# Attention scores moved to plain fp32 matmuls on single transposed blocks, with staggered start columns for the block slots and the hh/hl activations

A Trainium2 kernel in Tile, reviewed for correctness before it was run.

## The reference

~~~python
import math
import jax, jax.numpy as jnp
from jax import lax
import numpy as np
D_MODEL = 1024
BATCH = 1
SEQ = 256
DEPTH = 2
DEC_BATCH = 1
DEC_SEQ = 256
PAST_LEN = 128
A_HEADS = 8
A_HEAD_DIM = 64
B_GROUPS = ((128, 1), (512, 4), (2048, 16))
N_GROUPS = 3
B_HEADS = 8
B_HEAD_DIM = 64
X_HEADS = 4
X_HEAD_DIM = 64
N_MEM = 256
D_FF = 2816
CONV_WIDTH = 3
ROPE_THETA = 500000.0
Q_BLOCK = 128
BAND_BLOCK = 64
EPS = 1e-6
NEG_INF = -1e30
N_A_LAYERS = (DEPTH + 1) // 2
N_B_LAYERS = DEPTH // 2
X_WIDTH = X_HEADS * X_HEAD_DIM
A_IN = 4 * A_HEADS * A_HEAD_DIM + 2 * A_HEADS * A_HEAD_DIM + X_WIDTH
A_OUT = 2 * A_HEADS * A_HEAD_DIM + X_WIDTH
B_IN = 3 * N_GROUPS * B_HEADS * B_HEAD_DIM + X_WIDTH
B_OUT = B_HEADS * B_HEAD_DIM + X_WIDTH
kernel_name = 'hybrid_diff_dilated_memory_encoder'
def rms_norm(x, g):
    xf = x.astype(jnp.float32)
    y = xf * lax.rsqrt(jnp.mean(xf * xf, axis=-1, keepdims=True) + EPS)
    return (y * g.astype(jnp.float32)).astype(x.dtype)
def rope_tables(S, dh):
    rot = dh // 4
    half = rot // 2
    inv = ROPE_THETA ** (-(jnp.arange(half, dtype=jnp.float32) * 2.0 / rot))
    ang = jnp.arange(S, dtype=jnp.float32)[:, None] * inv[None, :]
    return jnp.cos(ang), jnp.sin(ang)
def apply_rope(t, cos, sin):
    half = cos.shape[-1]
    rot = 2 * half
    tf = t[..., :rot].astype(jnp.float32)
    t1, t2 = tf[..., :half], tf[..., half:]
    c = cos[None, :, None, :]
    s = sin[None, :, None, :]
    r = jnp.concatenate([t1 * c - t2 * s, t2 * c + t1 * s], axis=-1).astype(t.dtype)
    return jnp.concatenate([r, t[..., rot:]], axis=-1)
def diff_mixer(p, cos, sin, q_g, k_g, lam_p, subln_g, lam_init):
    B, S, _ = p.shape
    H, dh = A_HEADS, A_HEAD_DIM
    qk = p[..., :4 * H * dh].reshape(B, S, 4 * H, dh)
    q = apply_rope(rms_norm(qk[:, :, :2 * H], q_g), cos, sin)
    k = apply_rope(rms_norm(qk[:, :, 2 * H:], k_g), cos, sin)
    q = q.reshape(B, S, 2, H, dh).transpose(2, 0, 1, 3, 4)
    k = k.reshape(B, S, 2, H, dh).transpose(2, 0, 1, 3, 4)
    v = p[..., 4 * H * dh:].reshape(B, S, H, 2 * dh)
    lp = lam_p.astype(jnp.float32)
    lam = jnp.exp(jnp.sum(lp[0] * lp[1])) - jnp.exp(jnp.sum(lp[2] * lp[3])) + lam_init
    scale = 1.0 / math.sqrt(dh)
    nb = S // Q_BLOCK
    qb = q.reshape(2, B, nb, Q_BLOCK, H, dh).transpose(2, 0, 1, 3, 4, 5)
    def block(qblk):
        s = jnp.einsum('mbqhd,mbkhd->mbhqk', qblk, k).astype(jnp.float32) * scale
        pr = jax.nn.softmax(s, axis=-1)
        a = pr[0] - lam * pr[1]
        return jnp.einsum('bhqk,bkhe->bqhe', a.astype(v.dtype), v)
    o = lax.map(block, qb)
    o = o.transpose(1, 0, 2, 3, 4).reshape(B, S, H, 2 * dh)
    o = rms_norm(o, subln_g) * (1.0 - lam_init)
    return o.reshape(B, S, H * 2 * dh)
def dilated_group(q, k, v, dil, radius):
    B, S, H, dh = q.shape
    L = S // dil
    def to_res(t):
        return t.reshape(B, L, dil, H, dh).transpose(0, 2, 1, 3, 4).reshape(B * dil, L, H, dh)
    qr, kr, vr = to_res(q), to_res(k), to_res(v)
    bq = math.gcd(L, BAND_BLOCK)
    nb = L // bq
    W = bq + 2 * radius
    pad = ((0, 0), (radius, radius), (0, 0), (0, 0))
    kp = jnp.pad(kr, pad)
    vp = jnp.pad(vr, pad)
    idx = jnp.arange(nb)[:, None] * bq + jnp.arange(W)[None, :]
    kb = kp[:, idx]
    vb = vp[:, idx]
    qb = qr.reshape(B * dil, nb, bq, H, dh)
    s = jnp.einsum('bnqhd,bnkhd->bnhqk', qb, kb).astype(jnp.float32) * (1.0 / math.sqrt(dh))
    kpos = idx - radius
    qpos = jnp.arange(nb)[:, None] * bq + jnp.arange(bq)[None, :]
    rel = kpos[:, None, :] - qpos[:, :, None]
    valid = (jnp.abs(rel) <= radius) & (kpos[:, None, :] >= 0) & (kpos[:, None, :] < L)
    s = jnp.where(valid[None, :, None], s, NEG_INF)
    lse = jax.nn.logsumexp(s, axis=-1)
    pr = jnp.exp(s - lse[..., None])
    o = jnp.einsum('bnhqk,bnkhd->bnqhd', pr.astype(v.dtype), vb)
    o = o.reshape(B, dil, L, H, dh).transpose(0, 2, 1, 3, 4).reshape(B, S, H, dh)
    lse = lse.transpose(0, 1, 3, 2).reshape(B, dil, L, H).transpose(0, 2, 1, 3).reshape(B, S, H)
    return o, lse
def dilated_mixer(p, cos, sin, q_g, k_g):
    B, S, _ = p.shape
    G, H, dh = N_GROUPS, B_HEADS, B_HEAD_DIM
    n = G * H * dh
    q = p[..., :n].reshape(B, S, G, H, dh)
    k = p[..., n:2 * n].reshape(B, S, G, H, dh)
    v = p[..., 2 * n:].reshape(B, S, G, H, dh)
    outs, lses = [], []
    for g, (window, dil) in enumerate(B_GROUPS):
        qg = apply_rope(rms_norm(q[:, :, g], q_g[g]), cos, sin)
        kg = apply_rope(rms_norm(k[:, :, g], k_g[g]), cos, sin)
        o, lse = dilated_group(qg, kg, v[:, :, g], dil, (window // 2) // dil)
        outs.append(o)
        lses.append(lse)
    w = jax.nn.softmax(jnp.stack(lses, axis=0), axis=0)
    o = jnp.einsum('gbsh,gbshd->bshd', w.astype(p.dtype), jnp.stack(outs, axis=0))
    return o.reshape(B, S, H * dh)
def memory_attention(xq, mk, mv):
    s = jnp.einsum('bqhd,bkhd->bhqk', xq, mk).astype(jnp.float32) * (1.0 / math.sqrt(X_HEAD_DIM))
    pr = jax.nn.softmax(s, axis=-1)
    return jnp.einsum('bhqk,bkhd->bqhd', pr.astype(mv.dtype), mv)
def conv_ffn(h, w_up, conv_w, conv_b, w_down):
    u = h @ w_up
    up = jnp.pad(u, ((0, 0), (1, 1), (0, 0)))
    u = up[:, :-2] * conv_w[0] + up[:, 1:-1] * conv_w[1] + up[:, 2:] * conv_w[2] + conv_b
    a, b = u[..., :D_FF], u[..., D_FF:]
    return (jax.nn.silu(a) * b) @ w_down
def trunk(x, mem, norm_mix, norm_mem, w_mem_kv, xq_norm, xk_norm, a_w_in, a_w_out, a_q_norm, a_k_norm,
          a_lambda, a_subln, b_w_in, b_w_out, b_q_norm, b_k_norm, norm_ffn, w_up, conv_w, conv_b, w_down):
    B, S, _ = x.shape
    M = mem.shape[1]
    cos_a, sin_a = rope_tables(S, A_HEAD_DIM)
    cos_b, sin_b = rope_tables(S, B_HEAD_DIM)
    for i in range(DEPTH):
        j = i // 2
        h = rms_norm(x, norm_mix[i])
        kv = (rms_norm(mem, norm_mem[i]) @ w_mem_kv[i]).reshape(B, M, 2, X_HEADS, X_HEAD_DIM)
        mk = rms_norm(kv[:, :, 0], xk_norm[i])
        mv = kv[:, :, 1]
        if i % 2 == 0:
            p = h @ a_w_in[j]
            lam_init = 0.8 - 0.6 * math.exp(-0.3 * i)
            mixed = diff_mixer(p[..., :-X_WIDTH], cos_a, sin_a, a_q_norm[j], a_k_norm[j],
                               a_lambda[j], a_subln[j], lam_init)
            w_out = a_w_out[j]
        else:
            p = h @ b_w_in[j]
            mixed = dilated_mixer(p[..., :-X_WIDTH], cos_b, sin_b, b_q_norm[j], b_k_norm[j])
            w_out = b_w_out[j]
        xq = rms_norm(p[..., -X_WIDTH:].reshape(B, S, X_HEADS, X_HEAD_DIM), xq_norm[i])
        cross = memory_attention(xq, mk, mv).reshape(B, S, X_WIDTH)
        x = x + jnp.concatenate([mixed, cross], axis=-1) @ w_out
        x = x + conv_ffn(rms_norm(x, norm_ffn[i]), w_up[i], conv_w[i], conv_b[i], w_down[i])
    return x
def setup_inputs(seed: int = 0) -> dict:
    key = jax.random.key(seed)
    keys = iter(jax.random.split(key, 32))
    f32 = jnp.float32
    def nrm(shape, scale):
        return jax.random.normal(next(keys), shape, f32) * scale
    def gain(shape):
        return 1.0 + nrm(shape, 0.1)
    return {
        'x_prompt': nrm((BATCH, SEQ, D_MODEL), 1.0),
        'x_sample': nrm((DEC_BATCH, DEC_SEQ, D_MODEL), 1.0),
        'mem_prompt': nrm((BATCH, N_MEM, D_MODEL), 1.0),
        'mem_sample': nrm((DEC_BATCH, N_MEM, D_MODEL), 1.0),
        'norm_mix': gain((DEPTH, D_MODEL)),
        'norm_mem': gain((DEPTH, D_MODEL)),
        'w_mem_kv': nrm((DEPTH, D_MODEL, 2 * X_WIDTH), D_MODEL ** -0.5),
        'xq_norm': gain((DEPTH, X_HEAD_DIM)),
        'xk_norm': gain((DEPTH, X_HEAD_DIM)),
        'a_w_in': nrm((N_A_LAYERS, D_MODEL, A_IN), D_MODEL ** -0.5),
        'a_w_out': nrm((N_A_LAYERS, A_OUT, D_MODEL), A_OUT ** -0.5),
        'a_q_norm': gain((N_A_LAYERS, A_HEAD_DIM)),
        'a_k_norm': gain((N_A_LAYERS, A_HEAD_DIM)),
        'a_lambda': nrm((N_A_LAYERS, 4, A_HEAD_DIM), 0.1),
        'a_subln': gain((N_A_LAYERS, 2 * A_HEAD_DIM)),
        'b_w_in': nrm((N_B_LAYERS, D_MODEL, B_IN), D_MODEL ** -0.5),
        'b_w_out': nrm((N_B_LAYERS, B_OUT, D_MODEL), B_OUT ** -0.5),
        'b_q_norm': gain((N_B_LAYERS, N_GROUPS, B_HEAD_DIM)),
        'b_k_norm': gain((N_B_LAYERS, N_GROUPS, B_HEAD_DIM)),
        'norm_ffn': gain((DEPTH, D_MODEL)),
        'w_up': nrm((DEPTH, D_MODEL, 2 * D_FF), D_MODEL ** -0.5),
        'conv_w': jnp.array([0.0, 1.0, 0.0], f32)[None, :, None] + nrm((DEPTH, CONV_WIDTH, 2 * D_FF), 0.3),
        'conv_b': nrm((DEPTH, 2 * D_FF), 0.02),
        'w_down': nrm((DEPTH, D_FF, D_MODEL), D_FF ** -0.5),
    }
def reference(x_prompt, x_sample, mem_prompt, mem_sample, norm_mix, norm_mem, w_mem_kv, xq_norm, xk_norm,
              a_w_in, a_w_out, a_q_norm, a_k_norm, a_lambda, a_subln, b_w_in, b_w_out, b_q_norm, b_k_norm,
              norm_ffn, w_up, conv_w, conv_b, w_down):
    y_prompt = trunk(x_prompt, mem_prompt, norm_mix, norm_mem, w_mem_kv, xq_norm, xk_norm, a_w_in, a_w_out,
                     a_q_norm, a_k_norm, a_lambda, a_subln, b_w_in, b_w_out, b_q_norm, b_k_norm,
                     norm_ffn, w_up, conv_w, conv_b, w_down)
    y_sample = trunk(x_sample, mem_sample, norm_mix, norm_mem, w_mem_kv, xq_norm, xk_norm, a_w_in, a_w_out,
                     a_q_norm, a_k_norm, a_lambda, a_subln, b_w_in, b_w_out, b_q_norm, b_k_norm,
                     norm_ffn, w_up, conv_w, conv_b, w_down)
    return (y_prompt, y_sample)
_drawn_inputs = setup_inputs
def setup_inputs(seed=0):
    import zlib
    import numpy as np
    out = dict(_drawn_inputs(seed))
    spreads = {}
    factors = {'norm_mem': 5.725,
     'xq_norm': 8.0,
     'xk_norm': 8.0,
     'a_lambda': 4.591,
     'b_q_norm': 8.0,
     'b_k_norm': 7.567,
     'conv_b': 2.964}
    for name, (base, spread) in spreads.items():
        noise = np.random.default_rng([zlib.crc32(name.encode()), seed]).standard_normal(out[name].shape)
        drawn = base * np.exp(spread * noise) if base else spread * noise
        out[name] = __import__('jax').numpy.asarray(drawn.astype(out[name].dtype))
    for name, factor in factors.items():
        out[name] = (out[name] * factor).astype(out[name].dtype)
    return out
~~~

## The kernel before

This version passed the check below.

Parts that the change does not touch are left out, as marked.

~~~python
import heapq
import math
from collections import deque
from contextlib import ExitStack
import numpy as np
import concourse.bass as bass
import concourse.tile as tile
from concourse import mybir
from concourse._compat import with_exitstack
F32 = mybir.dt.float32
F32R = mybir.dt.float32r
BF16 = mybir.dt.bfloat16
AF = mybir.ActivationFunctionType
ALU = mybir.AluOpType
AX = mybir.AxisListType
D = 1024
KD = D // 128
NTOK = 512
NT = NTOK // 128
DFF = 2816
NFF = DFF // 128
FF_SPLIT = (10, 8, 4)
EPS = 1e-6
LAM_INIT = 0.8 - 0.6 * math.exp(0.0)
BIG = 1e30
QS = -0.125
N_BLK, N_W = 30, 6
X0_U, X1_U = 1, 3
FIRST = [(0, 0), (1, 0), (0, 1), (1, 1), (2, 0), (2, 1), (0, 2), (1, 2), (2, 2), (3, 0), (3, 1), (3, 2), (0, 3), (1, 3), (2, 3), (3, 3)]
X_AT = (1, 2, 3)
A_LAST = ("2", "3")
A_STEPS = [("M",), ("P", "q1", "k1"), ("P", "q2", "k2"), ("P", "v1", "q3"), ("P", "k3", "v2"), ("O", "0"), ("P", "v3"), ("O", "1"), ("O", "c")]
class Event:
    def __init__(self, sched):
        self.s, self.t, self.waiters, self.val = sched, None, [], None
    def set(self, t, val=None):
        self.t, self.val = t, val
        for g in self.waiters:
            self.s.push(max(self.s.now, t), g)
        self.waiters = []
class Sched:
    LAT = 0.2
    def __init__(self):
        self.now, self.heap, self.n = 0.0, [], 0
        self.free = {"PE": 0.0, "ACT": 0.0, "DVE": 0.0, "POOL": 0.0, "DMA": 0.0}
        self.live = 0
    def push(self, t, g):
# ... lines 48 to 52 left out
    def event(self):
        return Event(self)
    def op(self, eng, cost, lat=LAT):
        start = max(self.free[eng], self.now)
        self.free[eng] = start + cost
        return start + cost + lat
    def run(self):
        while self.heap:
            t, _, g = heapq.heappop(self.heap)
            self.now = max(self.now, t)
            try:
                y = next(g)
            except StopIteration:
                self.live -= 1
                continue
            if isinstance(y, Event):
                if y.t is None:
                    y.waiters.append(g)
                else:
                    self.push(max(self.now, y.t), g)
            else:
                self.push(max(self.now, y), g)
        assert self.live == 0, f"{self.live} parts never ran to their end"
class Slots:
    def __init__(self, sched, pool, name, n, shape):
        self.s, self.pool, self.name, self.shape = sched, pool, name, shape
        self.free = [(0.0, i) for i in range(n)]
        self.waiters = deque()
    def get(self, dt=F32):
        if self.free:
            j = min(range(len(self.free)), key=lambda i: self.free[i])
            t, i = self.free.pop(j)
            if t > self.s.now:
                yield t
        else:
            e = self.s.event()
            self.waiters.append(e)
            yield e
            i = e.val
        v = self.pool.tile(self.shape, dt, tag=f"{self.name}{i}", bufs=1, name=f"{self.name}{i}")
        return Slot(self, i, v)
    def put(self, i, t):
        if self.waiters:
            self.waiters.popleft().set(t, i)
        else:
            self.free.append((t, i))
class Lock:
    def __init__(self, sched):
        self.s, self.held, self.waiters = sched, False, deque()
    def get(self):
        if self.held:
            e = self.s.event()
            self.waiters.append(e)
            yield e
        self.held = True
    def put(self):
        if self.waiters:
            self.waiters.popleft().set(self.s.now)
        else:
            self.held = False
class Slot:
    def __init__(self, owner, i, v):
        self.owner, self.i, self.v = owner, i, v
    def done(self, t):
        self.owner.put(self.i, t)
def c_act(n, ptr=0, acc=0):
    return 0.095 + n / 1200 + 0.06 * ptr + 0.09 * acc
def c_dve(n, ptr=0, fast=False):
    return 0.07 + n / (1920 if fast else 960) + 0.06 * ptr
def c_pool(n):
    return 0.13 + n * 2.1 / 960
def c_mm(n, fp32=False):
    return n / 2400 * (4 if fp32 else 1) + 0.002
T_PE = 0.109
def unit_plan():
# ... lines 128 to 133 left out
    def out(name, row):
        for c in range(2):
            plan.append((name, 0, range(row // 128, row // 128 + 2), [cr(512 * c, 512)]))
    def ffn(layer):
        base = 0
        for j, n in enumerate(FF_SPLIT):
# ... lines 140 to 148 left out
            base += n
    def granules(name, layer, halves):
        for i in range(0, len(halves), 2):
            cols = sum(halves[i:i + 2], [])
# ... lines 153 to 165 left out
    def g_b(p, *blocks):
        return [cr(kind * 1536 + g * 512 + p * 128) for kind, g in blocks]
    def pair_b(p):
        h = [g_b(p, (0, 0), (0, 1)), g_b(p, (0, 2), (1, 0)), g_b(p, (1, 1), (1, 2)), g_b(p, (2, 0), (2, 1))]
        return h + ([[cr(4096 + p * 128, 256)]] if p % 2 == 0 else [])
    A_HALF = {"q": q_a, "k": k_a, "v": v_a}
    granules("a_w_in", 0, [[cr(3072, 256)], q_a(0), k_a(0), v_a(0)])
    for st in A_STEPS:
        if st[0] == "M":
            mem(0)
        elif st[0] == "P":
            granules("a_w_in", 0, [A_HALF[x](int(x2)) for x, x2 in st[1:]])
        else:
            out("a_w_out", {"0": 0, "1": 256, "2": 512, "3": 768, "c": 1024}[st[1]])
    for x in A_LAST:
        out("a_w_out", {"0": 0, "1": 256, "2": 512, "3": 768, "c": 1024}[x])
    ffn(0)
    granules("b_w_in", 0, [[cr(4608, 256)]] + sum((pair_b(p) for p in range(4)), []))
    out("b_w_out", 0)
    out("b_w_out", 512)
    out("b_w_out", 256)
    ffn(1)
    return plan
def packed_weights(inputs):
    plan = unit_plan()
    w = np.empty((len(plan), 128, 1024), np.float32)
    for u, (name, layer, rows, cols) in enumerate(plan):
        a = inputs[name][layer]
        dst = w[u].reshape(128, len(rows), 1024 // len(rows))
        for j, k in enumerate(rows):
            c = 0
            for lo, hi in cols:
                dst[:, j, c:c + hi - lo] = a[k * 128:k * 128 + 128, lo:hi]
                c += hi - lo
    return w
@with_exitstack
def trunk_kernel(ctx: ExitStack, tc: tile.TileContext, io: dict, out: bass.AP):
    nc = tc.nc
    S = Sched()
    ctx.enter_context(tc.manual_schedule())
    const = ctx.enter_context(tc.tile_pool(name="const", bufs=1))
    pool = ctx.enter_context(tc.tile_pool(name="pool", bufs=1))
    tail = ctx.enter_context(tc.tile_pool(name="tail", bufs=1))
    small = ctx.enter_context(tc.tile_pool(name="small", bufs=6))
    psum = ctx.enter_context(tc.tile_pool(name="psum", bufs=1, space=bass.MemoryType.PSUM))
    def slots(name, n, shape=(128, 512)):
        return Slots(S, pool, name, n, list(shape))
    blk = slots("blk", N_BLK)
    e_s = slots("e", 3)
    eT_s = slots("eT", 3)
    on_s = slots("on", 1)
    qn_s = slots("qn", 6)
    sq_s = slots("sq", 1)
    raw_s = slots("raw", 3, (128, 1024))
    wh_s = slots("wh", N_W, (128, 1024))
    wl_s = slots("wl", N_W, (128, 1024))
    def banks(name, n):
        return Slots(S, psum, name, n, [128, 512])
    acc_s = banks("acc", 3)
    sc_s = banks("sc", 2)
    tp_s = banks("tp", 2)
    o_s = banks("o", 1)
    def sm(n, name):
        return small.tile([128, n], F32, tag=f"{name}{n}", name=name)
    ident = const.tile([128, 128], F32, name="ident")
    perm_fwd = const.tile([128, 128], F32, name="perm_fwd")
    perm_bwd = const.tile([128, 128], F32, name="perm_bwd")
    gcols = const.tile([128, 12], F32, name="gcols")
    nlam = const.tile([128, 1], F32, name="nlam")
    mhalf = const.tile([128, 4], F32, name="mhalf")
    const.tile([128, 64], F32, name="spacer")
    X = const.tile([128, NT, D], F32, name="X")
# ... lines 238 to 243 left out
    mask = tail.tile([128, 2, 512], BF16, name="mask")
    subg = tail.tile([128, 128], F32, name="subg")
    convT = tail.tile([128, 2, 4, 2 * NFF], F32, name="convT")
    nc.vector.memset(mhalf, -0.5)
    gains = {}
    def load_gain(key, src):
        a = yield from blk.get()
        b = yield from blk.get()
        nc.sync.dma_start(a.v, src[0:512].partition_broadcast(128))
        nc.sync.dma_start(b.v, src[512:1024].partition_broadcast(128))
# ... lines 254 to 258 left out
    def w_loader():
        for u in range(len(plan)):
            for t in X_AT[0:1] if u == X0_U else X_AT[1:] if u == X1_U else ():
                load_x([t])
            r = yield from raw_s.get()
# ... lines 264 to 294 left out
    def row_scale(src, h):
        ss = sm(2, "ss")
        for j in range(2):
            nc.scalar.activation(h[j].v, src[j], AF.Square, scale=1.0 / 32, accum_out=ss[:, j:j + 1])
            t = S.op("ACT", c_act(512, 0, 1))
        yield t
        rstd = sm(1, "rstd")
# ... lines 302 to 306 left out
    def norm_transposed(src, gkey, ident_, evac, src_done=None):
# ... lines 308 to 314 left out
        def part(j):
            if j == 0:
                nc.vector.scalar_tensor_tensor(h[0].v, src[0], rstd, g[0].v, ALU.mult, ALU.mult)
                t = S.op("DVE", c_dve(512, 1))
            else:
                nc.scalar.activation(h[1].v, src[1], AF.Copy, scale=rstd)
                yield S.op("ACT", c_act(512, 1))
                nc.gpsimd.tensor_tensor(h[1].v, h[1].v, g[1].v, ALU.mult)
                t = S.op("POOL", c_pool(512))
            if src_done:
                src_done(j, t)
            yield t
            tp = yield from tp_s.get()
            for k in range(4):
                nc.tensor.transpose(tp.v[:, k * 128:k * 128 + 128], h[j].v[:, k * 128:k * 128 + 128], ident_)
                t = S.op("PE", T_PE)
            h[j].done(t)
            yield t
            yield from evac(j, tp)
            finished[j].set(S.now)
        S.spawn(part(1))
        S.spawn(part(0))
        for f in finished:
            yield f
    def evac_split(tp, src, hi, lo, n):
        nc.scalar.copy(hi, src)
        yield S.op("ACT", c_act(n))
        nc.vector.tensor_tensor(lo, src, hi.bitcast(F32), ALU.subtract)
        t = S.op("DVE", c_dve(n))
        if tp is not None:
            tp.done(t)
        yield t
    hh = const.tile([128, KD, NTOK], F32R, name="hh")
    hl = const.tile([128, KD, NTOK], F32R, name="hl")
    def norm_h(t, gkey, permuted, x_ev, h_ev):
        yield x_ev
        def evac(j, tp):
            v = tp.v.rearrange("p (k t) -> p k t", k=4)
            if permuted:
                s, i = divmod(t, 2)
                def dv(x):
                    y = x[:, 4 * j:4 * j + 4, s * 256:s * 256 + 256]
                    return y.rearrange("p k (r a) -> p k r a", a=16)[:, :, :, 8 * i:8 * i + 8]
                v = v.rearrange("p k (r a) -> p k r a", a=8)
            else:
                def dv(x):
                    return x[:, 4 * j:4 * j + 4, t * 128:t * 128 + 128]
            yield from evac_split(tp, v, dv(hh), dv(hl), 512)
        yield from norm_transposed([X[:, t, 0:512], X[:, t, 512:1024]], gkey, perm_fwd if permuted else ident, evac)
        h_ev.set(S.now)
    def norm_all(gkey, gsrc, permuted, x_evs, start=None):
# ... lines 366 to 383 left out
    CH = 2
    def fan_out(t, bank, posts):
# ... lines 386 to 390 left out
        for j, p in enumerate(posts):
            S.spawn(p(t, bank.v[:, 256 * j:256 * j + 256], done))
    def proj(name, posts, h_evs=None, permuted=False):
        n = len(posts)
        ku = 4 // n
        ws = []
        for t in range(NT):
            tt = slice(t * 128, t * 128 + 128)
            if h_evs:
                for x in (range(t // 2 * 2, t // 2 * 2 + 2) if permuted else (t,)):
                    yield h_evs[x]
            b = yield from acc_s.get()
            for u in range(KD // ku):
                if t == 0:
                    w = yield from next_unit(name, ku)
                    ws.append(w)
                wh, wl, done = ws[u]
                for k in range(ku):
                    kk = u * ku + k
                    mm3(b.v[:, 0:256 * n], hh[:, kk, tt], hl[:, kk, tt], wh[:, k, :], wl[:, k, :],
                        kk == 0, kk == KD - 1)
                    if n == 2 or k % CH == CH - 1:
                        yield S.free["PE"]
# ... lines 414 to 416 left out
    def proj_first(name, posts, h_evs):
        bks, ws, seen = {}, [], [0] * NT
        for u, t in FIRST:
# ... lines 420 to 422 left out
            yield h_evs[t]
            if t not in bks:
                bks[t] = yield from (acc_s, acc_s, acc_s, sc_s)[t].get()
            wh, wl, _ = ws[u]
            tt = slice(t * 128, t * 128 + 128)
            for k in range(2):
                kk = 2 * u + k
                mm3(bks[t].v, hh[:, kk, tt], hl[:, kk, tt], wh[:, k, :], wl[:, k, :],
                    seen[t] == 0, seen[t] == KD - 1)
                seen[t] += 1
                yield S.free["PE"]
            if seen[t] == KD:
                fan_out(t, bks[t], posts)
            if all((u, x) == (u, t) or FIRST.index((u, x)) < FIRST.index((u, t)) for x in range(NT)):
                ws[u][2](S.free["PE"])
    class QBlock:
        def __init__(self, a):
            self.a = a
        def done(self, t):
            for x in self.a:
                x.done(t)
    class KBlock:
        def __init__(self, a, lo):
            self.a, self.lo = a, lo
        def done(self, t):
            for x in self.a + [self.lo]:
                x.done(t)
    def half(h):
        return slice(64 * h, 64 * h + 64)
    def block_evac(kind, bufs, tp, g):
        if kind == "-":
            nc.scalar.activation(bufs[0].v, tp.v, AF.Copy, scale=g)
            t = S.op("ACT", c_act(512, 1))
            yield t
            tp.done(t)
            return bufs[0]
        for h in range(2):
            pr = half(h)
            nc.scalar.activation(bufs[h].v[pr], tp.v[pr], AF.Copy, scale=g[pr])
            yield S.op("ACT", c_act(512, 1))
        for h in range(2):
            pr, po = half(h), half(1 - h)
            lo = bufs[2].v[pr] if kind == "k" else bufs[h].v[po]
            nc.vector.scalar_tensor_tensor(lo, tp.v[pr], g[pr], bufs[h].v[pr].bitcast(F32), ALU.mult, ALU.subtract)
            t = S.op("DVE", c_dve(512, 1))
        tp.done(t)
        yield t
        if kind == "q":
            return QBlock(bufs)
        for h in range(2):
            nc.vector.tensor_copy(bufs[h].v[half(1 - h)], bufs[h].v[half(h)].bitcast(F32))
            t = S.op("DVE", c_dve(512, 0, True))
        yield t
        return KBlock(bufs[0:2], bufs[2])
    def qk_post(rope, gcol, kinds, ev):
        qns = [None] * 2
        evs = [S.event() for _ in range(NT)]
        def post(t, ps, done):
            s, i = divmod(t, 2)
            if i == 0:
                qns[s] = S.event()
                x = yield from qn_s.get()
                qns[s].set(S.now, x)
            sq = yield from sq_s.get()
            nc.scalar.activation(sq.v[:, 0:256], ps, AF.Square)
            yield S.op("ACT", c_act(256))
            ss = sm(4, "ss")
            nc.vector.tensor_reduce(ss, sq.v[:, 0:256].rearrange("p (a d) -> p a d", d=64), AX.X, ALU.add)
            te = S.op("DVE", c_dve(256))
            sq.done(te)
            yield te
            rstd = sm(4, "rstd")
            nc.gpsimd.tensor_scalar(ss, ss, 1.0 / 64, EPS, ALU.mult, ALU.add)
            nc.gpsimd.tensor_tensor(rstd, ss, mhalf[:, 0:4], ALU.pow)
            yield S.op("POOL", 1.15)
            yield qns[s]
            v = qns[s].val.v[:, 256 * i:256 * i + 256].rearrange("p (h d) -> p h d", d=64)
            nc.vector.tensor_tensor(v, ps.rearrange("p (h d) -> p h d", d=64),
                                    rstd.unsqueeze(2).to_broadcast([128, 4, 64]), ALU.mult)
            te = S.op("DVE", c_dve(256))
            done(te)
            yield te
            if rope is not None:
                m = small.tile([128, 2, 2, 2, 16], F32, tag="ropew", bufs=2, name="ropew")
                w = v.rearrange("p (b h) d -> p b h d", b=2)
                def rp(a, lo, n):
                    return rope[:, a, i, :, lo:lo + n].unsqueeze(2).to_broadcast([128, 2, 2, n])
                nc.gpsimd.tensor_tensor(m[:, 0], w[:, :, :, 0:16], rp(0, 0, 16), ALU.mult)
                nc.gpsimd.tensor_tensor(m[:, 1, :, :, 0:8], w[:, :, :, 8:16], rp(1, 0, 8), ALU.mult)
                nc.gpsimd.tensor_tensor(m[:, 1, :, :, 8:16], w[:, :, :, 0:8], rp(1, 8, 8), ALU.mult)
                nc.gpsimd.tensor_tensor(w[:, :, :, 0:16], m[:, 0], m[:, 1], ALU.add)
                yield S.op("POOL", 2 * c_pool(64) + 2 * c_pool(32))
            evs[t].set(S.now)
            if t == NT - 1:
                for e in evs:
                    yield e
                dst = []
                for b in range(2):
                    bufs = []
                    for _ in range({"-": 1, "q": 2, "k": 3}[kinds[b]]):
                        d = yield from blk.get(F32 if kinds[b] == "-" else F32R)
                        bufs.append(d)
                    tp = yield from tp_s.get()
                    for x in range(NT):
                        src = qns[x // 2].val.v.rearrange("p (t c) -> p t c", t=2)
                        nc.tensor.transpose(tp.v[:, x * 128:x * 128 + 128], src[:, x % 2, b * 128:b * 128 + 128],
                                            ident)
                        te = S.op("PE", T_PE)
                    yield te
                    d = yield from block_evac(kinds[b], bufs, tp, gcol[b])
                    dst.append(d)
                for q in qns:
                    q.val.done(te)
                ev.set(S.now, dst)
        return post
    def v_post(ev):
        vs = [None, None]
        ready = [S.event() for _ in range(NT)]
        def post(t, ps, done):
            s, i = divmod(t, 2)
            if i == 0:
                vs[s] = S.event()
                x = yield from blk.get()
                vs[s].set(S.now, x)
            yield vs[s]
            nc.scalar.copy(vs[s].val.v[:, 256 * i:256 * i + 256], ps)
            te = S.op("ACT", c_act(256))
            done(te)
            ready[t].set(te)
            if t == NT - 1:
                for e in ready:
                    yield e
                ev.set(S.now, [v.val for v in vs])
            yield te
        return post
    def mem_tiles(l, evs):
        t = yield from load_gain(("mem", l), io["norm_mem"][l])
        loaded = [S.event() for _ in range(NT)]
        def load():
            for i in range(NT):
                m = []
                for j in range(2):
                    b = yield from blk.get()
                    m.append(b)
                    nc.sync.dma_start(b.v, io["mem"][:, i, 512 * j:512 * j + 512])
# ... lines 568 to 570 left out
        def one(i):
            yield loaded[i]
            m = loaded[i].val
            out_ = [None, None]
            def evac(j, tp):
                hi = yield from blk.get(F32R)
                lo = yield from blk.get(F32R)
                yield from evac_split(tp, tp.v, hi.v, lo.v, 512)
                out_[j] = (hi, lo)
            yield from norm_transposed([x.v for x in m], ("mem", l), ident, evac, lambda j, te: m[j].done(te))
# ... lines 581 to 583 left out
        for g in gains.pop(("mem", l)):
            g.done(S.now)
    def mem_proj(l, mT, posts):
        ws = []
        for t in range(NT):
# ... lines 589 to 624 left out
    def evac_seq(src, hi, lo, s, permuted):
        if permuted:
            src = src.rearrange("p (q b r) -> p q b r", q=2, r=2)
        nc.scalar.copy(seq_view(hi.v, s, permuted), src)
        yield S.op("ACT", c_act(256))
        nc.vector.tensor_tensor(seq_view(lo.v, s, permuted), src, seq_view(hi.v.bitcast(F32), s, permuted),
                                ALU.subtract)
        yield S.op("DVE", c_dve(256))
    def out_T(o, cols, tiles, s, permuted):
        tp = yield from tp_s.get()
        for j in range(len(tiles)):
            for i in range(2):
                c = cols[j][i]
                nc.tensor.transpose(tp.v[:, (2 * j + i) * 128:(2 * j + i) * 128 + 128], o.v[:, c:c + 128],
                                    perm_bwd if permuted else ident)
                te = S.op("PE", T_PE)
        yield te
        for j, (hi, lo) in enumerate(tiles):
            yield from evac_seq(tp.v[:, 256 * j:256 * j + 256], hi, lo, s, permuted)
        tp.done(S.now)
    def hi_lo():
        hi = yield from blk.get(F32R)
        lo = yield from blk.get(F32R)
        return hi, lo
    sc_lock = Lock(S)
    def sc_pair():
# ... lines 651 to 654 left out
        return a, b
    def softmax2(sc):
        v = sc.v.rearrange("p (m k) -> p m k", m=2)
        mn = sm(2, "mn")
        nc.vector.tensor_reduce(mn, v, AX.X, ALU.min)
        t = S.op("DVE", c_dve(512))
        e = yield from e_s.get()
        yield t
        ssum = sm(2, "ssum")
        ev = e.v.rearrange("p (m k) -> p m k", m=2)
        for m in range(2):
            nc.scalar.activation(ev[:, m, :], v[:, m, :], AF.Exp, scale=-1.0, bias=mn[:, m:m + 1],
                                 accum_out=ssum[:, m:m + 1])
            t = S.op("ACT", c_act(256, 1, 1))
        sc.done(t)
        yield t
        return e, ssum
    def scores(sc, parts):
        for c, q, tq, k, ks in parts:
            n = ks.stop - ks.start
            if isinstance(q, QBlock):
                for h in range(2):
                    nc.tensor.matmul(sc[h].v[:, c:c + n], q.a[h].v[:, tq], k.a[h].v[:, ks], start=True, stop=False)
                for h in range(2):
                    nc.tensor.matmul(sc[h].v[:, c:c + n], q.a[h].v[half(h), tq], k.lo.v[half(h), ks],
                                     start=False, stop=True)
                t = S.op("PE", 4 * c_mm(n))
            else:
                for h in range(2):
                    nc.tensor.matmul(sc[h].v[:, c:c + n], q.v[half(h), tq], k.v[half(h), ks], start=True, stop=True)
                    t = S.op("PE", c_mm(n, True))
        return t
    def take(slots_, ev):
        x = yield from slots_.get()
        ev.set(S.now, x)
    def attn_cross(xq_ev, mk_ev, mv_ev, permuted, res):
        yield xq_ev
        yield mk_ev
        yield mv_ev
        xqT, mkT, mv = xq_ev.val, mk_ev.val, mv_ev.val
        tiles = []
        for b in range(2):
            x = yield from hi_lo()
            tiles.append(x)
        parts = []
        def unit(t, h, sc, te, o_ev, rs, fin):
            yield te
            e, ssum = yield from softmax2(sc)
            nc.vector.reciprocal(rs[:, t % 2, :, h], ssum)
            S.op("DVE", 0.09)
            eT = yield from transpose_e(e, 4)
            yield o_ev
            o = o_ev.val.v.rearrange("p (t b h d) -> p t b h d", t=2, b=2, h=2)
            for b in range(2):
                for kt in range(2):
                    c = kt * 256 + (2 * b + h) * 64
                    i = 2 * b + kt
                    nc.tensor.matmul(o[:, t % 2, b, h, :], eT.v[:, i * 128:i * 128 + 128], mv[t // 2].v[:, c:c + 64],
                                     start=(kt == 0), stop=(kt == 1))
                    te = S.op("PE", c_mm(128, True))
            eT.done(te)
            fin.set(te)
        def finish(s, o_ev, rs, fins, part):
# ... lines 718 to 720 left out
            nc.vector.tensor_tensor(on.v.rearrange("p (a d) -> p a d", d=64),
                                    o_ev.val.v.rearrange("p (a d) -> p a d", d=64),
                                    rs.rearrange("p t b h -> p (t b h)").unsqueeze(2).to_broadcast([128, 8, 64]),
                                    ALU.mult)
            te = S.op("DVE", c_dve(512))
            o_ev.val.done(te)
            yield te
# ... lines 728 to 753 left out
    def attn_a(q_ev, k_ev, v_ev, res):
# ... lines 755 to 758 left out
        parts = []
        def unit(t, h, sc, te, o_ev, fin):
            yield te
            e, ssum = yield from softmax2(sc)
# ... lines 763 to 837 left out
        for h in range(2):
            res[h].set(S.now, tiles[h])
    def attn_b(q01, q2k0, k12, v01_ev, v2_ev, vcol, last_v2, res):
        for x in (q01, q2k0, k12):
            yield x
# ... lines 843 to 845 left out
        rs = sm(8, "rs").rearrange("p (t h) -> p t h", h=2)
        def unit(t, h, sc, te, fin):
            s, qi = divmod(t, 2)
            yield te
# ... lines 850 to 903 left out
        res.set(S.now, tile_)
    def add_x(ps, t, c, ev, last):
        cc = slice(c * 512, c * 512 + 512)
        nc.vector.tensor_tensor(X[:, t, cc], X[:, t, cc], ps.v, ALU.add)
# ... lines 908 to 937 left out
    def out_proj_last(name, groups, x_evs):
        ws = []
        for s in range(2):
            for g, res in enumerate(groups):
# ... lines 942 to 960 left out
                if s == 1:
                    for w in ws[g]:
                        w[2](S.free["PE"])
                    for a in acts:
                        for x in a:
                            x.done(S.free["PE"])
    def ffn_post(l, i, bks, ev):
        cv = []
        for j in range(2):
# ... lines 970 to 1009 left out
    DOWN_BANKS = (acc_s, o_s, acc_s, sc_s)
    LAST_BANKS = (acc_s, acc_s, sc_s, sc_s)
    def ffn(l, h_evs, x_evs, mT=None, mposts=None):
        base = 0
        for half, n in enumerate(FF_SPLIT):
# ... lines 1015 to 1125 left out
    def setup():
# ... lines 1127 to 1137 left out
        for h in range(2):
            nc.vector.memset(gcols[64 * h:64 * h + 16, 2:6], 1.0)
            nc.vector.memset(gcols[64 * h:64 * h + 16, 8:12], 1.0)
        nc.vector.tensor_scalar(growb[:, 0:4, :], growb[:, 0:4, :], QS, None, ALU.mult)
        lv = lamin.rearrange("p (a b) d -> p a b d", b=2)
        lampr = lv[:, :, 0, :]
        nc.vector.tensor_tensor(lampr, lampr, lv[:, :, 1, :], ALU.mult)
        lams = small.tile([128, 2], F32, bufs=1, name="lams")
        nc.vector.tensor_reduce(lams, lampr, AX.X, ALU.add)
        yield S.op("DVE", 1.0)
        lame = small.tile([128, 2], F32, bufs=1, name="lame")
        nc.scalar.activation(lame, lams, AF.Exp)
        yield S.op("ACT", 1.5)
        nc.vector.tensor_tensor(nlam, lame[:, 1:2], lame[:, 0:1], ALU.subtract)
        nc.vector.tensor_scalar(nlam, nlam, -LAM_INIT, None, ALU.add)
        nc.vector.tensor_scalar(subg, subg, 1.0 - LAM_INIT, None, ALU.mult)
        S.op("DVE", 0.3)
        for key, which, rids in (("aq", 0, (0, 0)), ("ak", 0, (4, 4)), ("b0", 1, (1, 2)), ("b1", 1, (3, 5)),
                                 ("b2", 1, (6, 7))):
            tab = ropes[key]
            for b in range(2):
                g = growb[:, rids[b], :]
                def gb(lo):
                    return g[:, lo:lo + 8].unsqueeze(1).to_broadcast([128, 2, 8])
                def tb(i):
                    return cs[:, which, i]
                nc.gpsimd.tensor_tensor(tab[:, 0, :, b, 0:8], tb(0), gb(0), ALU.mult)
                nc.gpsimd.tensor_tensor(tab[:, 0, :, b, 8:16], tb(0), gb(8), ALU.mult)
                nc.gpsimd.tensor_tensor(tab[:, 1, :, b, 0:8], tb(1), gb(8), ALU.mult)
                nc.gpsimd.tensor_tensor(tab[:, 1, :, b, 8:16], tb(2), gb(0), ALU.mult)
                yield S.op("POOL", 0.7)
        st.done(S.now)
        for j in range(2):
            m = yield from blk.get()
            nc.sync.dma_start(m.v, io["c_mask"][:, j])
            yield S.now + 8.0
            nc.vector.tensor_copy(mask[:, j], m.v)
            m.done(S.op("DVE", 0.4))
        nc.sync.dma_start(convT, io["conv"])
        nc.sync.dma_start(perm_fwd, io["c_perm_fwd"])
        nc.sync.dma_start(perm_bwd, io["c_perm_bwd"])
    for key in ("aq", "ak", "b0", "b1", "b2"):
        ropet = tail.tile([128, 2, 2, 2, 16], F32, name=f"rope_{key}")
        ropes[key] = ropet
    def gc(*cols):
        return [gcols[:, c:c + 1] for c in cols]
    G_XQ, G_AQ, G_BQ = (0, 1), 2, (3, 4, 5)
    G_XK, G_AK, G_BK = (6, 7), 8, (9, 10, 11)
    def main():
        ev = S.event
        xq, mk, mv = ev(), ev(), ev()
        cross = [ev(), ev()]
        mT = [ev() for _ in range(NT)]
        halves = [qk_post(None, gc(G_XQ[0], G_XQ[0]), "qq", xq)]
        outs = []
        for p in range(4):
            q, k, v = ev(), ev(), ev()
            halves += [qk_post(ropes["aq"], gc(G_AQ, G_AQ), "qq", q), qk_post(ropes["ak"], gc(G_AK, G_AK), "kk", k), v_post(v)]
            res = [ev(), ev()]
            outs.append(res)
            S.spawn(attn_a(q, k, v, res))
        yield from proj_first("a_w_in", halves[0:2], h0)
        S.spawn(mem_tiles(0, mT))
        yield from proj("a_w_in", halves[2:4])
        S.spawn(attn_cross(xq, mk, mv, False, cross))
        a_outs = {"c": cross, **{str(i): x for i, x in enumerate(outs)}}
        for st in A_STEPS:
            if st[0] == "M":
                yield from mem_proj(0, mT, [qk_post(None, gc(G_XK[0], G_XK[0]), "kk", mk), v_post(mv)])
            elif st[0] == "P":
                yield from proj("a_w_in", [halves[1 + 3 * int(n) + "qkv".index(x)] for x, n in st[1:]])
            else:
                yield from out_proj("a_w_out", a_outs[st[1]], None)
        x1 = [ev() for _ in range(NT)]
        h1 = norm_all("f0", io["norm_ffn"][0], False, x1)
        yield from out_proj_last("a_w_out", [a_outs[x] for x in A_LAST], x1)
        x2 = [ev() for _ in range(NT)]
        mT = [ev() for _ in range(NT)]
        xq, mk, mv = ev(), ev(), ev()
        h2 = norm_all("h1", io["norm_mix"][1], True, x2, mv)
        yield from ffn(0, h1, x2, mT, [qk_post(None, gc(G_XK[1], G_XK[1]), "kk", mk), v_post(mv)])
        cross = [ev(), ev()]
        halves = [qk_post(None, gc(G_XQ[1], G_XQ[1]), "qq", xq)]
        S.spawn(attn_cross(xq, mk, mv, True, cross))
        outs = []
        for p in range(4):
            q01, q2k0, k12, v01 = ev(), ev(), ev(), ev()
            halves += [qk_post(ropes["b0"], gc(G_BQ[0], G_BQ[1]), "q-", q01), qk_post(ropes["b1"], gc(G_BQ[2], G_BK[0]), "-k", q2k0),
                       qk_post(ropes["b2"], gc(G_BK[1], G_BK[2]), "--", k12), v_post(v01)]
            if p % 2 == 0:
                v2 = ev()
                halves.append(v_post(v2))
            res = ev()
            outs.append(res)
            S.spawn(attn_b(q01, q2k0, k12, v01, v2, (p % 2) * 128, p % 2 == 1, res))
        for i in range(0, len(halves), 2):
            yield from proj("b_w_in", halves[i:i + 2], h2 if i == 0 else None, True)
        yield from out_proj("b_w_out", outs[0:2], None)
        x3 = [ev() for _ in range(NT)]
        h3 = norm_all("f1", io["norm_ffn"][1], False, x3)
        yield from out_proj_last("b_w_out", [cross, outs[2:4]], x3)
        yield from ffn(1, h3, None)
    S.spawn(main())
    S.run()
def constants():
# ... lines 1243 to 1255 left out
    for q in range(2):
        tq = tok[q * 128:q * 128 + 128]
        mask[:, q, 0:256] = np.where(np.abs(tok[None, :] - tq[:, None]) <= 64, f(0), big)
        mask[:, q, 256:384] = np.where(tq[None, :] % 4 == tq[:, None] % 4, f(0), big)
        mask[:, q, 384:512] = np.where(tq[None, :] % 16 == tq[:, None] % 16, f(0), big)
    half = 8
    inv = f(500000.0) ** (-(np.arange(half, dtype=f) * f(2.0) / f(16)))
    ang = np.arange(256, dtype=f)[:, None] * inv.astype(f)[None, :]
    c, s = np.cos(ang).astype(f), np.sin(ang).astype(f)
    rope = np.zeros((128, 2, 3, 2, 8), f)
    for which, order in enumerate((p, tok)):
        for i, tab in enumerate((c, -s, s)):
            rope[:, which, i] = tab[order].reshape(2, 128, 8).transpose(1, 0, 2)
    return {"c_ident": ident, "c_perm_fwd": fwd, "c_perm_bwd": bwd, "c_mask": mask, "c_rope": rope}
def kernel(**inputs):
    import concourse.bacc as _bacc
    from concourse.bass_utils import run_bass_kernel_spmd as _run
    inputs = {k: np.asarray(v) for k, v in inputs.items()}
    nc = _bacc.Bacc("TRN2", target_bir_lowering=False, num_devices=1)
    arrays = constants()
    arrays["w"] = packed_weights(inputs)
# ... lines 1277 to 1282 left out
    arrays["gcols"] = np.stack([np.tile(g, 2) for g in q + k], axis=1)
# ... lines 1284 to 1290 left out
    for name, a in arrays.items():
        io[name] = nc.dram_tensor(name, a.shape, mybir.dt.from_np(a.dtype), kind="ExternalInput").ap()
    out = nc.dram_tensor("y", (128, NT, D), F32, kind="ExternalOutput").ap()
# ... lines 1294 to 1299 left out
~~~

## The change

The change drops the hi/lo split of the query and key blocks: each transposed block is evacuated once into one fp32 slot, and `scores` issues one fp32 matmul per head half. This frees several `blk` slots per head pair and removes the extra ScalarE and VectorE passes of `block_evac`. The `blk` slots, `hh` and `hl` are each widened by 16 columns, and their data begins at a staggered column, so that buffers start at different address phases. `N_BLK` goes from 30 to 28 to pay for the wider slots.

~~~diff
--- before.py
+++ after.py
@@ -23,9 +23,9 @@
 EPS = 1e-6
 LAM_INIT = 0.8 - 0.6 * math.exp(0.0)
 BIG = 1e30
 QS = -0.125
-N_BLK, N_W = 30, 6
+N_BLK, N_W = 28, 6
 X0_U, X1_U = 1, 3
 FIRST = [(0, 0), (1, 0), (0, 1), (1, 1), (2, 0), (2, 1), (0, 2), (1, 2), (2, 2), (3, 0), (3, 1), (3, 2), (0, 3), (1, 3), (2, 3), (3, 3)]
 X_AT = (1, 2, 3)
 A_LAST = ("2", "3")
@@ -73,10 +73,10 @@
             else:
                 self.push(max(self.now, y), g)
         assert self.live == 0, f"{self.live} parts never ran to their end"
 class Slots:
-    def __init__(self, sched, pool, name, n, shape):
-        self.s, self.pool, self.name, self.shape = sched, pool, name, shape
+    def __init__(self, sched, pool, name, n, shape, phase=0):
+        self.s, self.pool, self.name, self.shape, self.phase = sched, pool, name, shape, phase
         self.free = [(0.0, i) for i in range(n)]
         self.waiters = deque()
     def get(self, dt=F32):
         if self.free:
@@ -88,10 +88,12 @@
             e = self.s.event()
             self.waiters.append(e)
             yield e
             i = e.val
-        v = self.pool.tile(self.shape, dt, tag=f"{self.name}{i}", bufs=1, name=f"{self.name}{i}")
-        return Slot(self, i, v)
+        at = i * self.phase % 16
+        shape = [self.shape[0], self.shape[1] + (16 if self.phase else 0)]
+        v = self.pool.tile(shape, dt, tag=f"{self.name}{i}", bufs=1, name=f"{self.name}{i}")
+        return Slot(self, i, v[:, at:at + self.shape[1]])
     def put(self, i, t):
         if self.waiters:
             self.waiters.popleft().set(t, i)
         else:
@@ -207,11 +209,11 @@
     pool = ctx.enter_context(tc.tile_pool(name="pool", bufs=1))
     tail = ctx.enter_context(tc.tile_pool(name="tail", bufs=1))
     small = ctx.enter_context(tc.tile_pool(name="small", bufs=6))
     psum = ctx.enter_context(tc.tile_pool(name="psum", bufs=1, space=bass.MemoryType.PSUM))
-    def slots(name, n, shape=(128, 512)):
-        return Slots(S, pool, name, n, list(shape))
-    blk = slots("blk", N_BLK)
+    def slots(name, n, shape=(128, 512), phase=0):
+        return Slots(S, pool, name, n, list(shape), phase)
+    blk = slots("blk", N_BLK, phase=1)
     e_s = slots("e", 3)
     eT_s = slots("eT", 3)
     on_s = slots("on", 1)
     qn_s = slots("qn", 6)
@@ -343,10 +345,12 @@
         t = S.op("DVE", c_dve(n))
         if tp is not None:
             tp.done(t)
         yield t
-    hh = const.tile([128, KD, NTOK], F32R, name="hh")
-    hl = const.tile([128, KD, NTOK], F32R, name="hl")
+    hht = const.tile([128, KD * NTOK + 16], F32R, name="hh")
+    hlt = const.tile([128, KD * NTOK + 16], F32R, name="hl")
+    hh = hht[:, 4:4 + KD * NTOK].rearrange("p (k t) -> p k t", k=KD)
+    hl = hlt[:, 12:12 + KD * NTOK].rearrange("p (k t) -> p k t", k=KD)
     def norm_h(t, gkey, permuted, x_ev, h_ev):
         yield x_ev
         def evac(j, tp):
             v = tp.v.rearrange("p (k t) -> p k t", k=4)
@@ -434,48 +438,11 @@
             if seen[t] == KD:
                 fan_out(t, bks[t], posts)
             if all((u, x) == (u, t) or FIRST.index((u, x)) < FIRST.index((u, t)) for x in range(NT)):
                 ws[u][2](S.free["PE"])
-    class QBlock:
-        def __init__(self, a):
-            self.a = a
-        def done(self, t):
-            for x in self.a:
-                x.done(t)
-    class KBlock:
-        def __init__(self, a, lo):
-            self.a, self.lo = a, lo
-        def done(self, t):
-            for x in self.a + [self.lo]:
-                x.done(t)
     def half(h):
         return slice(64 * h, 64 * h + 64)
-    def block_evac(kind, bufs, tp, g):
-        if kind == "-":
-            nc.scalar.activation(bufs[0].v, tp.v, AF.Copy, scale=g)
-            t = S.op("ACT", c_act(512, 1))
-            yield t
-            tp.done(t)
-            return bufs[0]
-        for h in range(2):
-            pr = half(h)
-            nc.scalar.activation(bufs[h].v[pr], tp.v[pr], AF.Copy, scale=g[pr])
-            yield S.op("ACT", c_act(512, 1))
-        for h in range(2):
-            pr, po = half(h), half(1 - h)
-            lo = bufs[2].v[pr] if kind == "k" else bufs[h].v[po]
-            nc.vector.scalar_tensor_tensor(lo, tp.v[pr], g[pr], bufs[h].v[pr].bitcast(F32), ALU.mult, ALU.subtract)
-            t = S.op("DVE", c_dve(512, 1))
-        tp.done(t)
-        yield t
-        if kind == "q":
-            return QBlock(bufs)
-        for h in range(2):
-            nc.vector.tensor_copy(bufs[h].v[half(1 - h)], bufs[h].v[half(h)].bitcast(F32))
-            t = S.op("DVE", c_dve(512, 0, True))
-        yield t
-        return KBlock(bufs[0:2], bufs[2])
-    def qk_post(rope, gcol, kinds, ev):
+    def qk_post(rope, gcol, ev):
         qns = [None] * 2
         evs = [S.event() for _ in range(NT)]
         def post(t, ps, done):
             s, i = divmod(t, 2)
@@ -517,21 +484,20 @@
                 for e in evs:
                     yield e
                 dst = []
                 for b in range(2):
-                    bufs = []
-                    for _ in range({"-": 1, "q": 2, "k": 3}[kinds[b]]):
-                        d = yield from blk.get(F32 if kinds[b] == "-" else F32R)
-                        bufs.append(d)
+                    d = yield from blk.get()
+                    dst.append(d)
                     tp = yield from tp_s.get()
                     for x in range(NT):
                         src = qns[x // 2].val.v.rearrange("p (t c) -> p t c", t=2)
                         nc.tensor.transpose(tp.v[:, x * 128:x * 128 + 128], src[:, x % 2, b * 128:b * 128 + 128],
                                             ident)
                         te = S.op("PE", T_PE)
                     yield te
-                    d = yield from block_evac(kinds[b], bufs, tp, gcol[b])
-                    dst.append(d)
+                    nc.scalar.activation(d.v, tp.v, AF.Copy, scale=gcol[b])
+                    tp.done(S.op("ACT", c_act(512, 1)))
+                    yield S.free["ACT"] + S.LAT
                 for q in qns:
                     q.val.done(te)
                 ev.set(S.now, dst)
         return post
@@ -671,19 +637,11 @@
         return e, ssum
     def scores(sc, parts):
         for c, q, tq, k, ks in parts:
             n = ks.stop - ks.start
-            if isinstance(q, QBlock):
-                for h in range(2):
-                    nc.tensor.matmul(sc[h].v[:, c:c + n], q.a[h].v[:, tq], k.a[h].v[:, ks], start=True, stop=False)
-                for h in range(2):
-                    nc.tensor.matmul(sc[h].v[:, c:c + n], q.a[h].v[half(h), tq], k.lo.v[half(h), ks],
-                                     start=False, stop=True)
-                t = S.op("PE", 4 * c_mm(n))
-            else:
-                for h in range(2):
-                    nc.tensor.matmul(sc[h].v[:, c:c + n], q.v[half(h), tq], k.v[half(h), ks], start=True, stop=True)
-                    t = S.op("PE", c_mm(n, True))
+            for h in range(2):
+                nc.tensor.matmul(sc[h].v[:, c:c + n], q.v[half(h), tq], k.v[half(h), ks], start=True, stop=True)
+            t = S.op("PE", c_mm(n, True))
         return t
     def take(slots_, ev):
         x = yield from slots_.get()
         ev.set(S.now, x)
@@ -1187,13 +1145,13 @@
         ev = S.event
         xq, mk, mv = ev(), ev(), ev()
         cross = [ev(), ev()]
         mT = [ev() for _ in range(NT)]
-        halves = [qk_post(None, gc(G_XQ[0], G_XQ[0]), "qq", xq)]
+        halves = [qk_post(None, gc(G_XQ[0], G_XQ[0]), xq)]
         outs = []
         for p in range(4):
             q, k, v = ev(), ev(), ev()
-            halves += [qk_post(ropes["aq"], gc(G_AQ, G_AQ), "qq", q), qk_post(ropes["ak"], gc(G_AK, G_AK), "kk", k), v_post(v)]
+            halves += [qk_post(ropes["aq"], gc(G_AQ, G_AQ), q), qk_post(ropes["ak"], gc(G_AK, G_AK), k), v_post(v)]
             res = [ev(), ev()]
             outs.append(res)
             S.spawn(attn_a(q, k, v, res))
         yield from proj_first("a_w_in", halves[0:2], h0)
@@ -1202,9 +1160,9 @@
         S.spawn(attn_cross(xq, mk, mv, False, cross))
         a_outs = {"c": cross, **{str(i): x for i, x in enumerate(outs)}}
         for st in A_STEPS:
             if st[0] == "M":
-                yield from mem_proj(0, mT, [qk_post(None, gc(G_XK[0], G_XK[0]), "kk", mk), v_post(mv)])
+                yield from mem_proj(0, mT, [qk_post(None, gc(G_XK[0], G_XK[0]), mk), v_post(mv)])
             elif st[0] == "P":
                 yield from proj("a_w_in", [halves[1 + 3 * int(n) + "qkv".index(x)] for x, n in st[1:]])
             else:
                 yield from out_proj("a_w_out", a_outs[st[1]], None)
@@ -1214,17 +1172,17 @@
         x2 = [ev() for _ in range(NT)]
         mT = [ev() for _ in range(NT)]
         xq, mk, mv = ev(), ev(), ev()
         h2 = norm_all("h1", io["norm_mix"][1], True, x2, mv)
-        yield from ffn(0, h1, x2, mT, [qk_post(None, gc(G_XK[1], G_XK[1]), "kk", mk), v_post(mv)])
+        yield from ffn(0, h1, x2, mT, [qk_post(None, gc(G_XK[1], G_XK[1]), mk), v_post(mv)])
         cross = [ev(), ev()]
-        halves = [qk_post(None, gc(G_XQ[1], G_XQ[1]), "qq", xq)]
+        halves = [qk_post(None, gc(G_XQ[1], G_XQ[1]), xq)]
         S.spawn(attn_cross(xq, mk, mv, True, cross))
         outs = []
         for p in range(4):
             q01, q2k0, k12, v01 = ev(), ev(), ev(), ev()
-            halves += [qk_post(ropes["b0"], gc(G_BQ[0], G_BQ[1]), "q-", q01), qk_post(ropes["b1"], gc(G_BQ[2], G_BK[0]), "-k", q2k0),
-                       qk_post(ropes["b2"], gc(G_BK[1], G_BK[2]), "--", k12), v_post(v01)]
+            halves += [qk_post(ropes["b0"], gc(G_BQ[0], G_BQ[1]), q01), qk_post(ropes["b1"], gc(G_BQ[2], G_BK[0]), q2k0),
+                       qk_post(ropes["b2"], gc(G_BK[1], G_BK[2]), k12), v_post(v01)]
             if p % 2 == 0:
                 v2 = ev()
                 halves.append(v_post(v2))
             res = ev()
~~~

## The check

The check is the build for the chip, then a run in the instruction-level simulator with its race detector on. The run must end, and the outputs must be finite and agree with the reference within bounds. The ways it can end:

A. it passes
B. a data race: two accesses to the same memory (SBUF, PSUM or DRAM) that nothing orders, a PSUM bank conflict among them
C. a semaphore race: a wait that different increments can meet, or an increment or clear that is not ordered with a wait and can change what the wait sees
D. deadlock or hang: instructions wait on each other for ever, whether the build finds the cycle, the simulator stops, or the run times out
E. NaN or inf turns up in an output or on the way
F. wrong values: finite, but they differ from the reference by more than the check allows
G. a read of memory that was never written or still holds another tile's data, or an access out of bounds
H. the build refuses the kernel: no space, an operand or instruction that the hardware rules do not allow, or a check of the builder such as low-precision accumulation
I. the chip stops the program with an error

## The review, before the run

**SBUF space.** Before, `blk` took 30 × 2048 = 61440 B per partition. Now it takes 28 × 528 × 4 = 59136 B, and `hh` and `hl` grow by 64 B each. Even if each tile were rounded up to 128 B, the blocks are 28 × 2176 = 60928 B and the two activations add 256 B, which is still below the old total. Safe.

**Bounds of the shifted views.** `at = i * self.phase % 16` is at most 15, and 15 + 512 = 527 fits in 528. `hht[:, 4:4 + KD * NTOK]` ends at 4100 and `hlt[:, 12:...]` ends at 4108, both within 4112. No shown code touches the padding columns, so they cause no uninitialised read. PSUM, `raw`, `wh` and `wl` slots have phase 0 and keep their shapes.

**Views instead of tiles.** `Slot.v` is now always a slice. Besides direct use as an operand, the visible uses are `rearrange`, slicing, `bitcast` and DMA. The old code already applied these to slices, as in `bufs[h].v[pr].bitcast(F32)` and `dv(hh)`. Keeping only a view is also old practice: `sm(8, "rs").rearrange(...)`.

**Alignment.** Odd slots start 4 bytes off an 8-byte boundary, and the F32R hi/lo tiles from `hi_lo()` land there. The Trainium skill's SBUF page requires an operand to start at a multiple of its element size, which 4 bytes satisfies. A stricter builder rule for float32r would hit here, but nothing shown states one.

**Slot counts.**
- Layer A: a pair's q, k and v took 4 + 6 + 2 = 12 blocks and now takes 2 + 2 + 2 = 6. The cross query falls from 4 to 2.
- Layer B: q01, q2k0 and k12 fall from 3 + 4 + 2 to 2 + 2 + 2.
- These phases gain more than the two slots lost.
- The FFN gains nothing from the q/k change. The first part needs 10 × 2 = 20 hi/lo blocks, leaving 8.
- In layer 1 memory work overlaps `ffn(0)`. Its four tiles hold 16 hi/lo blocks plus 2 gains. With the last part's 8 blocks, if all were held at once, that would be 26 of 28.
- On that count, after the gains go back, 4 would remain, which covers mk (2, formerly 6) and mv (2) even before `mem_proj` returns any tile.
- A shortfall that never clears, because the waiting part and the releaser hold each other up, would trip `assert self.live == 0`. The bodies of `ffn` and `ffn_post` are not shown, so this is the place that deserves the least trust.

**New `qk_post` evacuation.** The order is `blk.get`, `tp_s.get`, four transposes, `yield te`, the ScalarE copy, then `tp.done(...)`. The bank returns only after its last reader is emitted. `ev.set(S.now, dst)` follows both copies. The `qn` slots are released after the last transpose. Tile derives the engine waits from these accesses.

**Consumers.** `dst` now holds plain `Slot` objects with `.v` and `.done`, the same interface the old "-" kind delivered. All visible `qk_post` calls lost the `kinds` argument, and the index into `halves` is unchanged. `QBlock` and `KBlock` have no visible user left.

**Scores in PSUM.** Each column range is one `start=True, stop=True` matmul, so no group depends on accumulation from another. By the skill's PSUM page, a later `first_mm` clears bits and not data, so ranges already written in the bank survive. `sc[0]` always receives rows 0-63 and `sc[1]` rows 64-127, in separate banks. Groups 1 and 2 of layer B already ran this fp32 path.

**Values.** The old split computed q_hi·k_hi + q_lo·k_hi + q_hi·k_lo. The fp32 product q·k over `half(h)` is the same quantity and should be at least as accurate. The gains and the factor `QS` still enter as before: through `scale=gcol[b]`, and for the 16 rotated dims of the a and b blocks through the rope tables. Operands are F32 from producer to matmul, with no mixed F32R pair.

**Cost model.** `scores` now charges `c_mm(n, True)` once for both halves. This only shifts emission times. The changed dataflow is gated by events and slots, not by these estimates.

**DMA.** The loads shown into shifted blocks still cover 128 partitions with contiguous 2048-byte rows at 4-byte-aligned starts.

Chances: A 80%, B 2%, C 1%, D 6%, E 1%, F 2%, G 2%, H 5%, I 1%.

Forecast: A

## The result

The version passed the check. It also gave the right result on a Trainium2 chip.

## Which parts matter

Each of these was run through the same check:

- the change without its part at lines 92 to 213 (from `v = self.pool.tile(self.shape, dt, tag=f"{self.name}{i}", bufs=1, name`) of the kernel before: passed the check

## Why

The full change passed the check, and it gave the right result on a Trainium2 chip. It also passed with its part at lines 92 to 213 left out. That part holds the padded tile and shifted slice in `get`, and `blk = slots("blk", N_BLK, phase=1)`. So the smaller pool, the new evacuation and the fp32 scores pass with or without staggered blocks.

**Shifted blocks.** `at = i * self.phase % 16` is at most 15, and the slice ends at column 527 of 528. `hh` ends at column 4100 and `hl` at 4108, both within 4112. Data and readers share one view, `v[:, at:at + self.shape[1]]`, so the padding is never read. Had `get` returned the whole tile, a full-view write such as `nc.scalar.activation(d.v, tp.v, AF.Copy, scale=gcol[b])` would have paired 528 columns with 512. The F32R tiles at 4-byte steps were accepted by the build.

**The evacuation in `qk_post`.** The code order is four transposes into `tp.v`, `yield te`, the ScalarE copy into `d.v`, then `tp.done(S.op("ACT", c_act(512, 1)))`. The bank goes back only after its last reader has been emitted, so the next tile of that tag waits for the copy. With `tp.done` before the `nc.scalar.activation` line and a yield between them, another part could take the bank, write its own tile and emit its own ScalarE copy of it ahead of this copy in the order of the code, which one slot cannot serve. `ev.set(S.now, dst)` stands after both copies, so no score is emitted before its operand is written.

**The scores in PSUM.** Each head half reads rows `half(h)` of both operands and writes `sc[h]`. Within one pair of score tiles, rows 0-63 go to one bank and rows 64-127 to the other. The Trainium skill's PSUM page says that two TensorE writes from different row tiles of one tiling mode into one bank and quadrant collide when they run at once. One shared bank for both heads would have set that up. Every column range is a single `start=True, stop=True` matmul. The clearing of written-bits by a later range therefore costs nothing: no matmul in `scores` adds to an earlier range, and the data stays.

**Types and values.** `blk.get()` defaults to F32, and q and k reach the matmul in that type. The old path formed q_hi·k_hi + q_lo·k_hi from 128 rows and added q_hi·k_lo. The new path forms q·k over 64 rows, the same quantity, with the lo·lo term that the old path dropped. The scale `gcol[b]` is applied once in both. Keeping a full 128-row contraction on the new blocks would have mixed two heads and given wrong values.

**Slots.** A layer-A pair falls from 12 blocks to 6. A layer-B pair falls from 9 q/k blocks to 6. That more than pays for the two slots lost in those phases. The run ended, so `assert self.live == 0` held with 28 slots, padded or not.

**What the evidence does not settle.** No run shows how many of the 28 blocks were in use at the peak, nor whether 27 would do. `hh` and `hl` were shifted in both passing runs, and the plain fp32 scores were in both. Neither was tested alone. Whether the staggering saves any time is also not shown.

## On a chip

The simulator run leaves open what depends on the real timing of engines and DMA queues. PSUM bank conflicts are among the races that the check looks for. For this version the stated chip run settles the result itself: it was right on a Trainium2 chip.

## The review in hindsight

The forecast was right. Two steps decided it. The first was the bounds count, "15 + 512 = 527 fits in 528". The second was the scores step, which saw that each column range is one complete matmul and that the two heads use separate banks.

The least complete step is the slot count for the memory work during `ffn(0)`. The "26 of 28" adds 16 hi/lo blocks, 2 gains and 8 FFN blocks. It does not mention the input tiles, which come from the same pool: `load` in `mem_tiles` takes two blocks per tile with `b = yield from blk.get()`. The figure survives that, because `part` calls `src_done`, which runs `m[j].done(te)`, before `yield from evac(j, tp)` takes the hi and lo blocks of that half. Parts that find no block wait for an event, so a full pool is not yet a deadlock, and the run did end. Which FFN parts the memory work meets rests on code that is not shown.

The review named this area as the least trusted, which was fair.

## What to carry to other kernels

When a slot pool shrinks, count every taker of the pool in the busiest phase, short-lived input tiles included, and check that a waiting part does not hold what its releaser needs. When a buffer gains padding and a shifted start, check the largest offset plus the length against the tile, and that all users go through the same view. When a split-precision product becomes one plain matmul, check that the contraction covers only the rows of that product, and that matmuls on different row tiles that can run at once do not write the same PSUM bank and quadrant.
